# A change to a kernel

A Trainium2 kernel in raw Bass. Each change is traced through the code before it is run; then its result is given, and at the end why.

## The inputs

From the reference program:

~~~python
D_MODEL = 2048
BATCH = 1
SEQ = 512
DEPTH = 1
DEC_BATCH = 8
DEC_SEQ = 8
PAST_LEN = 4096
PAGE_SIZE = 128
MIX_WIDTH = D_MODEL
LRU_WIDTH = MIX_WIDTH // 2
LRU_HEADS = 8
LRU_BLOCK = LRU_WIDTH // LRU_HEADS
LRU_C = 8.0
CONV_W = 4
DN_WIDTH = MIX_WIDTH - LRU_WIDTH
DN_HEADS = 8
DN_DK = 128
DN_DV = DN_WIDTH // DN_HEADS
DN_KEY = DN_HEADS * DN_DK
DN_CONV_CH = 2 * DN_KEY + DN_WIDTH
DN_CHUNK = 64
IN_COLS = 2 * LRU_WIDTH + DN_CONV_CH + DN_WIDTH + 2 * DN_HEADS
PEER_HEADS = 8
PEER_NKEYS = 128
PEER_N_EXPERTS = PEER_NKEYS * PEER_NKEYS
PEER_QDIM = 256
PEER_HALF = PEER_QDIM // 2
PEER_TOPK = 16
PEER_BLOCK = 128
NORM_EPS = 1e-6
kernel_name = 'hymba_rglru_gdn_peer_adaln_step'
~~~

The reference program's inputs, by name, type and shape:

~~~text
x_prompt: float32 [1, 512, 2048]
x_sample: float32 [8, 8, 2048]
state_lru_conv: float32 [1, 8, 3, 1024]
state_lru_h: float32 [1, 8, 1024]
state_dn_conv: float32 [1, 8, 3, 3072]
state_dn_S: float32 [1, 8, 8, 128, 128]
c_prompt: float32 [1, 2048]
c_sample: float32 [8, 2048]
w_ada: float32 [1, 2048, 12288]
b_ada: float32 [1, 12288]
norm_mix_w: float32 [1, 2048]
norm_ffn_w: float32 [1, 2048]
w_in: float32 [1, 2048, 6160]
lru_conv_w: float32 [1, 4, 1024]
lru_conv_b: float32 [1, 1024]
lru_wa: float32 [1, 8, 128, 128]
lru_ba: float32 [1, 1024]
lru_wx: float32 [1, 8, 128, 128]
lru_bx: float32 [1, 1024]
lru_lambda: float32 [1, 1024]
dn_conv_w: float32 [1, 4, 3072]
dn_A_log: float32 [1, 8]
dn_dt_bias: float32 [1, 8]
dn_norm_w: float32 [1, 128]
w_out: float32 [1, 2048, 2048]
peer_wq: float32 [1, 2048, 2048]
peer_subkeys: float32 [1, 8, 2, 128, 128]
peer_u: float32 [1, 16384, 2048]
peer_v: float32 [1, 16384, 2048]
final_norm_w: float32 [2048]
~~~

## The kernel

This version passes the check below. Parts that the changes do not touch are left out, as marked.

~~~python
from contextlib import ExitStack
import numpy as np
import concourse.bass as bass
from concourse import mybir
ALU = mybir.AluOpType
ACT = mybir.ActivationFunctionType
AX = mybir.AxisListType
F32 = mybir.dt.float32
F32R = mybir.dt.float32r
U32 = mybir.dt.uint32
P = 128
D = 2048
KT = D // P
# ... lines 14 to 17 left out
HT = T // 2
NC = 1 + NB
H = 8
# ... lines 21 to 31 left out
HALF = 8 * P
# ... lines 33 to 86 left out
class Nth:
    def __init__(self, c, i=0, per=0):
        self.c, self.i, self.per = c, i, per
        self.n = c + i * per
        self.slot = c % 4
        assert per % 4 == 0
    def plus(self, j):
        return Nth(self.c + j, self.i, self.per)
# ... lines 95 to 99 left out
def build(nc, a):
    stack = ExitStack()
    with stack:
# ... lines 103 to 120 left out
        raw_at = base[0]
        raw = sb("raw", [P, 2, HALF])
        whi = sb("whi", [P, 4, HALF], F32R)
# ... lines 124 to 131 left out
        after = base[0]
# ... lines 133 to 139 left out
        whole_halves = [(act_hi, act_lo, slice(th * HT, (th + 1) * HT)) for th in range(2)]
        parted = [(hi_s, lo_s, slice(0, SPT)), (hi_d, lo_d, slice(0, DT))]
        gps = ps("gps", [P, 4, NBANK])
# ... lines 143 to 149 left out
        W = Sems()
        W.loaded0, W.loaded1, W.hi, W.lo, W.used = sems(stack, "w_loaded0", "w_loaded1", "w_hi", "w_lo", "w_used")
        W.lo_dve, = sems(stack, "w_lo_dve")
        w_row = sems(stack, *(f"w_row{n}" for n in range(RING)))
        W.act_steps, W.dve_steps = sems(stack, "w_act_steps", "w_dve_steps")
        act_total, dve_total = [0], [0]
        W.loaded2, W.loaded3 = sems(stack, "w_loaded2", "w_loaded3")
        w_loaded = [W.loaded0, W.loaded1, W.loaded2, W.loaded3]
        raws = [raw[:, 0, :], raw[:, 1, :]]
        N_SHARED = 2 + 12 * H + 2 * KT + 4 * H + 18
        N_DEEP = N_SHARED - 2
        def by_dve(k):
            return k.c >= N_SHARED - 1 and k.slot == 3
        def lo_done(k):
            m = k.c - N_SHARED
            if by_dve(k):
                return W.lo_dve, m // 4 + 2 + k.i * (k.per // 4)
            if m < -4 or m < 0 and isinstance(k.n, int):
                return W.lo, k.n + 1
            return W.lo, N_SHARED + m // 4 * 3 + m % 4 + 1 + k.i * (k.per // 4 * 3)
        def deep(k):
            return k.c >= N_DEEP
        def raw_at(k):
            return (k.c - N_DEEP) % 4 if deep(k) else k.c % 2
        def raw_of(k):
            return raws[raw_at(k)]
        def loads(k):
            if not deep(k):
                return 16 * (k.c // 2 + 1) + k.i * (8 * k.per)
            before = N_DEEP // 2 if raw_at(k) < 2 else 0
            return 16 * (before + (k.c - N_DEEP) // 4 + 1) + k.i * (4 * k.per)
        def load_half(sp, src, k):
            if k.c >= N_DEEP + 2:
                sp.wait_ge(*lo_done(k.plus(-4)))
            elif not (isinstance(k.n, int) and k.n < 2):
                sp.wait_ge(*lo_done(k.plus(-2)))
            sp.dma_start(raw_of(k), src).then_inc(w_loaded[raw_at(k)], 16)
        def split_hi(act, k):
            act.wait_ge(w_loaded[raw_at(k)], loads(k))
            if not (isinstance(k.n, int) and k.n < 4):
                act.wait_ge(W.used, k.n - 3)
            act.copy(whi[:, k.slot, :], raw_of(k)).then_inc(W.hi, 1)
        def split_lo(pool, k):
            pool.wait_ge(W.hi, k.n + 1)
            pool.tensor_tensor(wlo[:, k.slot, :], raw_of(k), whi[:, k.slot, :].bitcast(F32),
                               ALU.subtract).then_inc(W.lo, 1)
        def split_lo_dve(dve, k):
            dve.wait_ge(W.hi, k.n + 1)
            dve.tensor_tensor(wlo[:, k.slot, :], raw_of(k), whi[:, k.slot, :].bitcast(F32),
                              ALU.subtract).then_inc(W.lo_dve, 1)
        def gemm_dense(pe, k, half, bank):
            pe.wait_ge(*lo_done(k))
            for kk in range(8):
                kt = half * 8 + kk
                hi, lo = (w[:, k.slot, kk * P:(kk + 1) * P] for w in (whi, wlo))
                for n, (w, x) in enumerate(((hi, hi_d), (hi, lo_d), (lo, hi_d))):
# ... lines 206 to 212 stand in the diff
                kt = half * 8 + kk
                if ready:
                    ready(pe, kt)
                hi, lo = (w[:, k.slot, kk * P:(kk + 1) * P] for w in (whi, wlo))
                for n, (w, part) in enumerate(((hi, 0), (hi, 1), (lo, 0))):
                    for th in range(2):
# ... lines 219 to 226 stand in the diff
        def samples(ap):
            return ap[:, TP:T].rearrange("p (b s) -> p b s", b=NB)
        def padded(ap, first, count):
            return ap[:, SB0:SB0 + NB * SP].rearrange("p (b s) -> p b s", b=NB)[:, :, first:first + count]
        ctx0 = stack.enter_context(ExitStack())
        S = Sems()
        S.consts, S.x, S.c, S.silu, S.ones = sems(ctx0, "p0_consts", "p0_x", "p0_c", "p0_silu", "p0_ones")
        S.sq, S.sqpe, S.stat, S.cs_hi, S.cs_lo = sems(ctx0, "p0_sq", "p0_sqpe", "p0_stat", "p0_cs_hi", "p0_cs_lo")
        S.rows, S.tr, S.added, S.pair = sems(ctx0, "p0_rows", "p0_tr", "p0_added", "p0_pair")
        s_wada = sems(ctx0, "p0_wada0", "p0_wada1", "p0_wada2", "p0_wada3")
        S.hi, S.lo_dve, S.lo_pool, S.used = sems(ctx0, "p0_hi", "p0_lo_dve", "p0_lo_pool", "p0_used")
        at2 = [after]
        gcol = sb("gcol", [P, H, NTT], at=at2)
        sp16 = sb("sp16", [P, H], at=at2)
        p3at = at2[0]
        lam = sb("lam", [P, H], at=at2)
        headv = sb("headv", [P, 2], at=at2)
        big = [sb(f"big{n}", [P, T], at=at2) for n in range(6)]
        small = [sb(f"small{n}", [P, H], at=at2) for n in range(5)]
        rowT = sb("rowT", [P, 4, T], at=at2)
        at0 = [act_at]
        KQ = 4
        wada = sb("wada", [P, 4, KQ, NBANK], at=at0)
        wada_hi = sb("wada_hi", [P, 4, KQ, NBANK], F32R, at=at0)
        at0 = [at2[0]]
        xT = sb("xT", [P, KT, T], at=at0)
        rB = sb("rB", [P, T], at=at0)
        amod = sb("amod", [P, KT, NC], at=at0)
        tmp = sb("tmp", [P, 4, T], at=at0)
        arow = sb("arow", [P, 2, NBANK], at=at0)
        ct = sb("ct", [P, KT, NC], at=at0)
        cs = sb("cs", [P, KT, NC], at=at0)
        sq = sb("sq", [P, 2, T], at=at0)
        csr = sb("csr", [P, KT, 2 * NC], F32R, at=at0)
        pair = sb("pair", [P, NC], at=at0)
        wada_lo = [sb(f"wada_lo{n}", [P, KQ, NBANK], F32R, at=[at]) for n, at in enumerate(
            (p3at, p3at + KQ * NBANK * 4, act_at + 8 * KQ * NBANK * 4, wlo_at + 2 * HALF * 4))]
        NGA = 6 * D // NBANK
        ON_POOL = 1
        ON_DVE = (0, 2, 3)
        def wada_lo_done(g, q):
            if q == ON_POOL:
                return S.lo_pool, g + 1
            return S.lo_dve, g * 3 + (ON_DVE.index(q) + 1)
        with nc.Block() as block:
            @block.sync
            def _(sp):
                sp.dma_start(const[:, :], a["consts"]).then_inc(S.consts, 16)
                sp.dma_start(vecs[:, :], a["vecs"]).then_inc(S.consts, 16)
                sp.dma_start(ct[:, :, :], a["c_t"]).then_inc(S.c, 16)
# ... lines 277 to 285 left out
                for n in range(2):
                    load_half(sp, a["w_ba"][n], Nth(n))
            def wada_rest(eng, g, q, sem):
                eng.wait_ge(S.hi, g * 4 + (q + 1))
                eng.tensor_tensor(wada_lo[q][:, :, :], wada[:, q], wada_hi[:, q].bitcast(F32), ALU.subtract).then_inc(sem, 1)
            @block.gpsimd
            def _(pool):
# ... lines 293 to 295 left out
                for n in range(2):
                    split_lo(pool, Nth(n))
            @block.scalar
            def _(act):
# ... lines 300 to 309 left out
                def wada_rounded(g):
                    for q in range(4):
                        act.wait_ge(s_wada[q], g * 16 + 16)
                        if not (isinstance(g, int) and g == 0):
                            act.wait_ge(S.used, g * 4 + (q - 3))
                        act.copy(wada_hi[:, q], wada[:, q]).then_inc(S.hi, 1)
# ... lines 316 to 324 left out
                for n in range(2):
                    split_hi(act, Nth(n))
            @block.tensor
            def _(pe):
# ... lines 329 to 337 left out
                pe.wait_ge(S.pair, 1)
                def products(g, slot):
                    if not (isinstance(g, int) and g < 2):
                        pe.wait_ge(S.rows, g - 1)
                    for q in range(4):
                        pe.wait_ge(*wada_lo_done(g, q))
                        for kk in range(KQ):
                            k = q * KQ + kk
                            pe.matmul(gps[0:2 * NC, slot, :], csr[:, k, :], wada_hi[:, q, kk, :],
                                      start=(k == 0), stop=False)
                            m = pe.matmul(gps[0:2 * NC, slot, :], csr[:, k, :], wada_lo[q][:, kk, :],
                                          start=False, stop=(k == KT - 1))
                        m.then_inc(S.used, 1)
                def turn(g, slot):
# ... lines 352 to 354 left out
                    for c in range(4):
                        m = pe.matmul(gps[:, 2 + slot, c * NC:(c + 1) * NC], arow[0:2 * NC, slot, c * P:(c + 1) * P],
                                      pair[0:2 * NC, :], start=True, stop=True)
# ... lines 358 to 368 left out
            def _(dve):
# ... lines 370 to 372 left out
                dve.tensor_tensor(pair[0:2 * NC, :], ident[0:2 * NC, 0:NC], ident[0:2 * NC, NC:2 * NC],
                                  ALU.add).then_inc(S.pair, 1)
# ... lines 375 to 377 left out
                def copy_row(g, slot):
                    dve.wait_ge(S.used, g * 4 + 4)
                    if not (isinstance(g, int) and g < 2):
                        dve.wait_ge(S.tr, g - 1)
                    dve.tensor_copy(arow[0:2 * NC, slot, :], gps[0:2 * NC, slot, :]).then_inc(S.rows, 1)
                def add_bias(g, slot):
                    dve.wait_ge(S.tr, g + 1)
                    turned = gps[:, 2 + slot, 0:4 * NC].rearrange("p (c n) -> p c n", n=NC)
# ... lines 386 to 388 left out
                def group(g, slot):
                    wada_rest(dve, g, 0, S.lo_dve)
                    if not isinstance(g, int) or g >= 1:
                        copy_row(g - 1, 1 - slot)
                    wada_rest(dve, g, 2, S.lo_dve)
                    if not isinstance(g, int) or g >= 2:
                        add_bias(g - 2, slot)
# ... lines 396 to 406 left out
        M.h, M.hi, M.lo_dve, M.lo_pool = sems(stack, "mod_h", "mod_hi", "mod_lo_dve", "mod_lo_pool")
        M.scales, M.normed, M.prompt = sems(stack, "mod_scales", "mod_normed", "mod_prompt")
        def modulate(before, src, rstd, amod, tmp, weight, shift, scale, layout):
            per = len(layout)
            on_dve = [k for k in range(KT) if k % 3 != 0]
            def rest(eng, k, sem):
                for hi, lo, cols in layout:
                    eng.tensor_tensor(lo[:, k, :], tmp[:, k % 4, cols], hi[:, k, :].bitcast(F32),
# ... lines 415 to 419 left out
            def dve_part(dve):
# ... lines 421 to 425 left out
                for k in range(KT + 2):
# ... lines 427 to 436 left out
                    if k - 2 in on_dve:
                        dve.wait_ge(M.hi, before + per * (k - 1))
                        rest(dve, k - 2, M.lo_dve)
            def act_part(act):
                act.wait_ge(M.scales, before // KT + 1)
                for k in range(KT):
# ... lines 443 to 448 left out
                    for hi, lo, cols in layout:
                        act.copy(hi[:, k, :], t[:, cols]).then_inc(M.hi, 1)
            def pool_part(pool):
                for k in range(KT):
                    if k not in on_dve:
                        pool.wait_ge(M.hi, before + per * (k + 1))
# ... lines 455 to 459 left out
        with ExitStack() as c2:
# ... lines 461 to 466 left out
            with nc.Block() as block:
                @block.sync
                def _(sp):
                    sp.dma_start(lam[:, :], a["lam_t"]).then_inc(S.in_, 16)
                    sp.dma_start(headv[0:H, :], a["head_v"]).then_inc(S.in_, 16)
                    for n in range(2 * AHEAD + 2):
                        load_half(sp, a["w_in"][n], Nth(2 + n))
# ... lines 474 to 477 left out
                def _(pool):
                    first_h[2](pool)
                    for n in range(2 * AHEAD + 2):
                        split_lo(pool, Nth(2 + n))
                @block.tensor
                def _(pe):
                    for n in range(2):
                        m = gemm_part(pe, Nth(n), n, 1, 0, 8, first_h[3])
                    pe.matmul(dps[:, 3, 0:1], ones[:, :], ones[:, 0:1], start=True, stop=True).then_inc(S.mm, 1)
                    for tile in range(AHEAD):
# ... lines 488 to 490 left out
                        for half in range(2):
                            gemm_part(pe, Nth(2 + 2 * tile + half), half, tile, 0, 8)
# ... lines 493 to 499 left out
                def _(act):
# ... lines 501 to 503 left out
                    for n in range(2):
                        split_hi(act, Nth(2 + n))
# ... lines 506 to 513 left out
                    for n in (4, 5):
                        split_hi(act, Nth(n))
# ... lines 516 to 522 left out
                    for n in range(6, 2 * AHEAD + 4):
                        split_hi(act, Nth(n))
# ... lines 525 to 603 left out
        N4 = 2 + 12 * H
        MIXES = 5
        mixin = sb("mixin", [P, KT, T], at=[after - KT * T * 4])
        with ExitStack() as c3:
            S = Sems()
            S.mix, S.mixhi, S.mixlo, S.mixlast = sems(c3, "p3_mix", "p3_mixhi", "p3_mixlo", "p3_mixlast")
# ... lines 610 to 614 left out
            S.evq, S.evk, S.evv, S.evz, S.cvq = sems(c3, "p3_evq", "p3_evk", "p3_evv", "p3_evz", "p3_cvq")
            S.cvk, S.cvv, S.slq = sems(c3, "p3_cvk", "p3_cvv", "p3_slq")
            S.rowsl, S.sq, S.nrm, S.invn, S.prod = sems(c3, "p3_rowsl", "p3_sq", "p3_nrm", "p3_invn", "p3_prod")
            S.gram, S.mind, S.expd, S.ktk, S.uinit = sems(c3, "p3_gram", "p3_mind", "p3_expd", "p3_ktk", "p3_uinit")
            S.tini, S.tcop, S.lm, S.qlev, S.qcop = sems(c3, "p3_tini", "p3_tcop", "p3_lm", "p3_qlev", "p3_qcop")
            S.dlev, S.upd, S.xs, S.rts, S.rtt = sems(c3, "p3_dlev", "p3_upd", "p3_xs", "p3_rts", "p3_rtt")
            S.rcs, S.vsm, S.vms, S.ats, S.oss = sems(c3, "p3_rcs", "p3_vsm", "p3_vms", "p3_ats", "p3_oss")
            S.dss0, S.dss1, S.sup0, S.sup1, S.rp = sems(c3, "p3_dss0", "p3_dss1", "p3_sup0", "p3_sup1", "p3_rp")
            S.rcp, S.vp, S.vcp, S.op, S.sup = sems(c3, "p3_rcp", "p3_vp", "p3_vcp", "p3_op", "p3_sup")
            S.ocp, S.osq, S.onrm, S.oinv, S.oout = sems(c3, "p3_ocp", "p3_osq", "p3_onrm", "p3_oinv", "p3_oout")
            S.sload, S.stcl, S.o_out, S.st_out, S.sst_out = \
                sems(c3, "p3_sload", "p3_stcl", "p3_o_out", "p3_st_out", "p3_sst_out")
            S.conv_out, = sems(c3, "p3_conv_out")
            spent_outs = range(S.mix.num, S.conv_out.num + 1)
            NL = LEVELS - 1
            SLOTS = 48
            def do_turns(eng, body, sem=None, total=None, steps=0):
                ch = Chain(eng, sem, total or [0])
                body(0, None, ch)
                with eng.Fori(1, H - 1) as i:
                    ch.enter(i - 1, steps)
                    body(i, i - 1, ch)
                ch.leave(H - 2)
                body(H - 1, H - 2, ch)
                body(None, H - 1, ch)
            def head_half(h, j):
                return Nth(2 + 12 * h + j) if isinstance(h, int) else Nth(2 + j, h, 12)
            def prefetched(h, j):
                return isinstance(h, int) and h == 0 and j < 2 * AHEAD + 2
            with nc.Block() as block:
                @block.sync
                def _(sp):
                    def body(h, g, ch):
                        A, B = h is not None, g is not None
                        for j in range(12):
                            if j == 2 and A:
                                if not isinstance(h, int) or h:
                                    sp.wait_ge(S.cvv, h)
                                    sp.wait_ge(S.scan, h)
                                sp.dma_start(pack[:, :], row(a["pack"], h)).then_inc(S.pack, 16)
                            if j == 1 and B:
                                sp.wait_ge(S.sst_out, g * 16 + 16)
                                sp.dma_start(sst[:, :, :], a["dn_s"][:, bass.ds(g, 1)].rearrange(
                                    "b h p v -> p (b h) v")).then_inc(S.sload, 16)
                            if A and not prefetched(h, j):
                                load_half(sp, row(a["w_in"], h * 12 + j), head_half(h, j))
                            if j == 9 and A:
                                sp.wait_ge(S.lruout, h + 1)
                                sp.dma_start(row(mixD, h), gy[:, :]).then_inc(S.lrust, 16)
                                sp.dma_start(row(a["lru_h_t"], h), hlast[:, :]).then_inc(S.lrust, 16)
                                if B:
                                    sp.wait_ge(S.prod, g + 1)
                                r = rowsD[h:h + 1] if isinstance(h, int) else rowsD[bass.ds(h, 1)]
                                sp.dma_start(rows[:, :, :].rearrange("p r t -> p (r t)"),
# ... lines 669 to 674 stand in the diff
                    for k in range(0, KT - 1, MIXES):
# ... lines 676 to 682 stand in the diff
                    def body(h, g, ch):
                        if h is not None:
                            for j in range(12):
# ... lines 686 to 711 stand in the diff
                                        if not isinstance(h, int) or h:
                                            pe.wait_ge((S.evv, S.evz)[tile], h)
                                    else:
                                        pe.wait_ge((S.sigr, S.sigi, S.evq, S.evk)[tile - 2], h + 1)
                                if later or tile >= AHEAD:
                                    gemm_part(pe, head_half(h, tile * 2 + part // 4), part // 4, pair, part % 4 * 2, 2)
                            if e == 3 and B:
                                pe.wait_ge(S.sq, g + 1)
                                for n in range(2):
                                    for th in range(2):
                                        m = pe.matmul(dps[:, 2 * n + th, 0:HT], ones[:, :],
                                                      sqs[:, n, th * HT:(th + 1) * HT], start=True, stop=True)
                                m.then_inc(S.nrm, 1)
                            if e == 9 and B:
                                pe.wait_ge(S.prod, g + 1)
                                for t in range(NTT):
                                    n = CH if t < NCH else TS
                                    c = slice(t * CH, t * CH + n)
                                    o = (dps[:, 0, c], dps[:, 1, c], dps[:, 3, c]) if t < NCH else (
                                        dps[0:TS, 2, 0:TS], dps[0:TS, 2, TS:2 * TS], dps[0:TS, 2, 2 * TS:2 * TS + P])
                                    pe.matmul(o[0], kc[:, c], kb[:, c], start=True, stop=True)
                                    pe.matmul(o[1], kc[:, c], qc[:, c], start=True, stop=True)
                                    m = pe.transpose(o[2], kgd[:, c], ident)
                                m.then_inc(S.gram, 1)
                            if e == 14 and A:
                                pe.wait_ge(S.convx, h + 1)
                                pe.wait_ge(S.evx, h + 1)
                                for th in range(2):
                                    m = pe.matmul(gps[:, th, 0:CONVW // 2], pack[:, 116:244],
                                                  xc[:, th * (CONVW // 2):(th + 1) * (CONVW // 2)], start=True, stop=True)
                                m.then_inc(S.gr, 1)
                            if e == 12 and B:
                                pe.wait_ge(S.uinit, g + 1)
                                pe.wait_ge(S.ktk, g + 1)
                                for t in range(NCH):
                                    c = slice(t * CH, (t + 1) * CH)
                                    pe.transpose(dps[:, 0, c], um[:, c], ident)
                                pe.transpose(dps[0:TS, 3, 0:TS], um[0:TS, TP:T], const[0:TS, 0:TS]).then_inc(S.tini, 1)
                            if e == 13 and B:
                                pe.wait_ge(S.sload, g * 16 + 16)
                                pe.wait_ge(S.tcop, g + 1)
                                for b in range(NB):
                                    m = pe.matmul(dps[:, 3, 192 + b * 16:192 + (b + 1) * 16], sst[:, b, :],
                                                  nkq[:, b, :, :], start=True, stop=True)
                                m.then_inc(S.xs, 1)
                            for l in range(1, LEVELS):
                                if e == 12 + 3 * (l - 1) + 2 and B:
                                    pe.wait_ge(S.lm, g * (LEVELS - 1) + l)
                                    if l == 1:
                                        pe.wait_ge(S.rts, g + 1)
# ... lines 762 to 836 left out
                def _(act):
                    def split(h, j):
                        split_hi(act, head_half(h, j))
                    def body(h, g, ch):
# ... lines 841 to 843 left out
                        def tile_done(tile):
                            act.wait_ge(W.used, head_half(h, 2 * tile + 1).n + 1)
# ... lines 846 to 862 left out
                        for e in range(SLOTS):
# ... lines 864 to 937 left out
                            if e == 40 and A:
                                evacuate(4, 1, (S.cvq, h + 1), S.evv)
# ... lines 940 to 967 left out
                        if A:
# ... lines 969 to 973 left out
                            act.activation(zc[:, HT:T], gps[:, 3, 0:HT], ACT.Silu).then_inc(S.evz, 1)
# ... lines 975 to 982 left out
                def _(dve):
# ... lines 984 to 990 left out
                    def body(h, g, ch):
# ... lines 992 to 997 left out
                        def conv(n, pad, out, ready, done, bias=None):
                            src = pads[:, pad, :]
                            dve.wait_ge(ready, h + 1)
# ... lines 1001 to 1019 left out
                        for e in range(SLOTS):
# ... lines 1021 to 1147 left out
                                conv(0, 1, e2, S.evq, S.cvq)
                            if e == 34 and A:
                                conv(1, 0, em, S.evk, S.cvk)
                            for t in range(NCH):
                                if e == 32 + 4 * t and B:
                                    dve.wait_ge(S.vp, g * NCH + t + 1)
                                    dve.tensor_copy(vn[:, 0, :], dps[:, 1, 0:P]).then_inc(S.vcp, 1)
                                if e == 33 + 4 * t and B:
                                    dve.wait_ge(S.op, g * NCH + t + 1)
                                    stt(st[:, :], st[:, :], eglast[:, t:t + 1], dps[:, 3, 0:P], ALU.mult,
                                        ALU.add).then_inc(S.sup, 1)
                                    dve.wait_ge(S.sup, g * NCH + t + 1)
                            if e == 42 and A:
                                dve.wait_ge(S.slq, h + 1)
                                conv(2, 1, e2, S.evv, S.cvv)
                            if e == 47 and B:
                                dve.wait_ge(S.oinv, g + 1)
                                dve.wait_ge(S.ocp, g + 1)
                                ch(stt(kb[:, :], kb[:, :], dnw, sqs[:, 1, :], ALU.mult, ALU.mult))
                                tt(kb[:, :], kb[:, :], zc, ALU.mult).then_inc(S.oout, 1)
                                dve.wait_ge(S.oout, g + 1)
                    do_turns(dve, body, W.dve_steps, dve_total, DVE_STEPS_A_TURN)
                    dve.wait_ge(S.mixlast, 1)
                    dve.tensor_tensor(act_lo[:, KT - 1, :], kb[:, :], act_hi[:, KT - 1, :].bitcast(F32),
                                      ALU.subtract).then_inc(S.mixlo, 1)
        N5 = N4 + 2 * KT
        X = Sems()
        X.saved, = sems(stack, "x_saved")
        at4 = [after]
        x1T = sb("x1T", [P, KT, T], at=at4)
        rB2 = sb("rB2", [P, T], at=at4)
        amod2 = sb("amod2", [P, KT, NC], at=at4)
        tmp2 = sb("tmp2", [P, 4, T], at=at4)
        p5at = at4[0]
        xin = sb("xin", [P, 2, T], at=at4)
        sq4 = sb("sq4", [P, 2, T], at=at4)
        def halves2(t):
            return t.rearrange("p (a t) -> p a t", a=2)
        def square_sums(pe, S, sq, m, first, last, banks=dps):
            pe.wait_ge(S.sq, m + 1)
            for th in range(2):
                r = pe.matmul(banks[:, th, 0:HT], ones[:, :], sq[:, th * HT:(th + 1) * HT], start=first, stop=last)
            r.then_inc(S.sqpe, 1)
        with ExitStack() as c4:
            S = Sems()
            S.xl0, = sems(c4, "p4_xl0")
            S.xl1, S.x1, S.sq, S.sqpe = sems(c4, "p4_xl1", "p4_x1", "p4_sq", "p4_sqpe")
            s_xl = [S.xl0, S.xl1]
            with nc.Block() as block:
                @block.sync
# ... lines 1198 to 1205 stand in the diff
                            if j < 2:
                                sp.wait_ge(S.x1, i * 2 + (j - 1))
                                sp.dma_start(xin[:, j, :], a["x_t"][:, bass.ds(i * 2 + j, 1), :].rearrange(
                                    "p k t -> p (k t)")).then_inc(s_xl[j], 16)
                    for n in range(2):
                        load_half(sp, a["w_q"][n], Nth(N5 + n))
                    sp.wait_ge(S.x1, KT)
                    sp.dma_start(x1D, x1T[:, :, :]).then_inc(X.saved, 16)
# ... lines 1214 to 1221 stand in the diff
                    for n in range(2):
                        split_hi(act, Nth(N5 + n))
                    act.wait_ge(S.sqpe, KT)
                    ch(act.activation(halves2(rB2[:, :]), dps[:, 0:2, 0:HT], ACT.Ln, bias=eps[:, :], scale=1.0 / D))
                    ch(act.activation(rB2[:, :], rB2[:, :], ACT.Exp, scale=-0.5))
                @block.gpsimd
# ... lines 1228 to 1235 stand in the diff
                    for n in range(2):
                        split_lo(pool, Nth(N5 + n))
                @block.tensor
                def _(pe):
                    def tile(m, k, pair):
                        if not (isinstance(m, int) and m < 2):
# ... lines 1242 to 1249 stand in the diff
                        square_sums(pe, S, sq4[:, 1, :], i * 2 - 1, False, False)
                        tile(i * 2 + 1, Nth(N4 + 2, i, 4), 1)
                        square_sums(pe, S, sq4[:, 0, :], i * 2, False, False)
                    square_sums(pe, S, sq4[:, 1, :], KT - 1, False, True)
                @block.vector
                def _(dve):
                    ch = Chain(dve, W.dve_steps, dve_total)
                    def residual(m, i, s):
                        n = N4 + 2 * s + 2
                        dve.wait_ge(W.used, n + i * 4)
                        dve.wait_ge(s_xl[s], i * 16 + 16)
                        at = bass.ds(m, 1)
                        x1 = x1T[:, at, :].rearrange("p k t -> p (k t)")
                        gate = modT[:, bass.ds(m + 2 * KT, 1), :].rearrange("p k n -> p (k n)")
                        pr = 2 * s
                        last = gps[:, pr + 1, TP - HT:HT].rearrange("p (b s) -> p b s", b=NB)
                        ch(dve.tensor_tensor(samples(x1), last, bc(gate[:, 1:NC].unsqueeze(2), [P, NB, NS]), ALU.mult))
                        ch(dve.tensor_tensor(x1[:, TP:T], x1[:, TP:T], xin[:, s, TP:T], ALU.add))
                        ch(dve.scalar_tensor_tensor(x1[:, 0:HT], gps[:, pr, 0:HT], gate[:, 0:1], xin[:, s, 0:HT],
                                                    ALU.mult, ALU.add))
                        dve.scalar_tensor_tensor(x1[:, HT:TP], gps[:, pr + 1, 0:TP - HT], gate[:, 0:1],
                                                 xin[:, s, HT:TP], ALU.mult, ALU.add).then_inc(S.x1, 1)
                        dve.wait_ge(S.x1, m + 1)
                        if not (isinstance(m, int) and m < 2):
                            dve.wait_ge(S.sqpe, m - 1)
                        dve.tensor_tensor(sq4[:, s, :], x1, x1, ALU.mult).then_inc(S.sq, 1)
                    residual(0, 0, 0)
                    residual(1, 0, 1)
                    with dve.Fori(1, KT // 2) as i:
                        ch.enter(i - 1, 6)
                        residual(i * 2, i, 0)
                        residual(i * 2 + 1, i, 1)
                    ch.leave(KT // 2 - 1)
        second_h = modulate(KT, x1T, rB2, amod2, tmp2, normw[1], 3 * KT, 4 * KT, two_layouts)
        N7 = N5 + 4 * H
        EARLY = 2
        at5 = [after]
        clo = sb("clo", [P, EARLY, NG, DT], F32R, at=at5)
        early = sb("early", [P, EARLY, NG, DT], at=[after])
        spi = sb("spi", [P, NST, H * TOPK], U32, at=at5)
        spg = sb("spg", [P, NST, H * TOPK], at=at5)
        xrow = sb("xrow", [P, D], at=at5)
        p7at = at5[0]
        identr = sb("identr", [P, P], F32R, at=[const_at + C_LEVEL * 4])
        rows4 = dps.rearrange("p b n -> p (b n)")
        slots = sb("slots", [P, NTT, 3, H * TOPK], at=at5)
        p6at = at5[0]
        at5 = [p5at]
        qt = sb("qt", [P, 2, T], at=at5)
        keys = sb("keys", [P, 2, NKEY], at=at5)
# ... lines 1300 to 1316 left out
        with ExitStack() as c5:
# ... lines 1318 to 1335 left out
            with nc.Block() as block:
                @block.sync
                def _(sp):
                    def body(h):
                        for j in range(4):
                            if not prefetched(h, j):
                                load_half(sp, row(a["w_q"], h * 4 + j), wq_half(h, j))
# ... lines 1343 to 1348 left out
                    for n in range(8 * EARLY):
                        load_half(sp, a["u"][n], Nth(N7 + n))
                    for n in range(2):
                        load_half(sp, a["v"][n], Nth(N7 + 8 * EARLY + n))
                @block.gpsimd
                def _(pool):
                    def body(h):
                        for j in range(4):
                            if not prefetched(h, j):
                                split_lo(pool, wq_half(h, j))
                    second_h[2](pool)
                    head_turns(pool, body)
                    for n in range(8 * EARLY + 2):
                        split_lo(pool, Nth(N7 + n))
                @block.tensor
                def _(pe):
# ... lines 1365 to 1375 left out
                    def body(h):
                        later = not isinstance(h, int) or h > 0
                        for s in range(2):
                            if later:
                                pe.wait_ge(S.qev, h * 2 + (s - 1))
                            for half in range(2):
                                gemm_part(pe, wq_half(h, 2 * s + half), half, s, 0, 8,
# ... lines 1383 to 1389 left out
                    def to_rows(tile):
                        for kt in range(KT):
                            o = rows4[:, kt * P:(kt + 1) * P]
                            pe.matmul(o, hi_s[:, kt, tile * P:(tile + 1) * P], identr[:, :], start=True, stop=False)
                            m = pe.matmul(o, lo_s[:, kt, tile * P:(tile + 1) * P], identr[:, :], start=False, stop=True)
# ... lines 1395 to 1399 left out
                    for c in range(EARLY * NG):
# ... lines 1401 to 1405 left out
                        for half in range(2):
                            gemm_dense(pe, Nth(N7 + 2 * c + half), half, c % 2)
                @block.scalar
                def _(act):
# ... lines 1410 to 1416 left out
                    def body(h):
                        later = not isinstance(h, int) or h > 0
                        for s in range(2):
                            for j in (2 * s + 2, 2 * s + 3):
                                split_hi(act, wq_half(h, j))
                            act.wait_ge(W.used, wq_half(h, 2 * s + 1).n + 1)
# ... lines 1423 to 1439 left out
                    for j in (2, 3):
                        split_hi(act, Nth(N7 + j))
# ... lines 1442 to 1445 left out
                    for c in range(EARLY * NG):
                        if c:
                            for j in (2 * c + 2, 2 * c + 3):
                                split_hi(act, Nth(N7 + j))
                        act.wait_ge(W.used, N7 + 2 * c + 2)
# ... lines 1451 to 1457 left out
                def _(dve):
# ... lines 1459 to 1474 left out
                    def body(h):
# ... lines 1476 to 1482 left out
                        for out, first, second in (
                                (cand[:, :, 0:WIDE], topv[:, :, 0, 0:4], topv[:, :, 1, :]),
                                (cand[:, :, WIDE:NCAND], topv[:, :, 0, 4:TOPK], topv[:, :, 1, 0:NARROW])):
                            both = [P, NTT, first.shape[2], second.shape[2]]
                            m = dve.tensor_tensor(out.rearrange("p t (a b) -> p t a b", b=both[3]),
                                                  bc(first.unsqueeze(3), both), bc(second.unsqueeze(2), both), ALU.add)
# ... lines 1489 to 1534 left out
        used_last, used = {}, {}
        for n in range(NSP):
            if n == RING0:
                free[0:0] = range(RING0, RING)
            slot = free.pop(0)
            if n != LAST0:
                free.append(slot)
            row_slot.append(slot)
            row_before.append(used_last.get(slot))
            used[slot] = used.get(slot, 0) + 1
            row_turn.append(used[slot])
            used_last[slot] = n
# ... lines 1547 to 1562 left out
        with ExitStack() as c6:
            S = Sems()
            S.tr, S.trev, S.first, S.apool, S.advec = sems(c6, "p6_tr", "p6_trev", "p6_first", "p6_apool", "p6_advec")
            S.b, S.mm, S.ev, S.out0, S.out1 = sems(c6, "p6_b", "p6_mm", "p6_ev", "p6_out0", "p6_out1")
            s_out = [S.out0, S.out1]
            with nc.Block() as block:
# ... lines 1569 to 1621 left out
                def _(pool):
# ... lines 1623 to 1625 left out
                    with pool.Fori(0, NGB // 4) as i:
                        for o in range(1, OCTS, 2):
                            pool.wait_ge(S.first, i * (OCTS // 2) + (o + 1) // 2)
                            times_gate(pool, o, tokens(i, o)).then_inc(S.apool, 1)
                @block.vector
                def _(dve):
# ... lines 1632 to 1638 left out
                    with dve.Fori(0, NGB // 4) as i:
                        ch.enter(i, OCTS // 2)
                        for o in range(OCTS):
                            dve.wait_ge(S.mm, i * QUADS + (2 * o + 2))
                            m = compare(ga[:, o % 2], 0, tokens(i, o))
                            if o % 2:
                                m.then_inc(S.first, 1)
# ... lines 1646 to 1668 left out
        with ExitStack() as c7:
# ... lines 1670 to 1716 left out
            with nc.Block() as block:
                @block.sync
                def _(sp):
# ... lines 1720 to 1725 left out
                    def A(g, buf, k, after):
                        for j in range(2 * NG):
                            if j == 0:
                                load_gates(g, buf)
                            if j < 6:
                                load_half(sp, row(a["u"], g * 8 + (j + 2)), k.plus(j + 2))
                            else:
                                load_half(sp, row(a["v"], g * 8 + (j - 6 - 8)), after.plus(j - 6))
                    def B(g, buf, k, after):
                        for s in range(8):
                            if s < 6:
                                load_half(sp, row(a["v"], g * 8 + (s + 2)), k.plus(s + 2))
                            elif not isinstance(g, int):
                                load_half(sp, row(a["u"], g * 8 + (s - 6 + 16)), after.plus(s - 6))
                            elif after is not None:
                                load_half(sp, row(a["v"], g * 8 + (s - 6 + 8)), after.plus(s - 6))
                            if isinstance(g, int) and after is not None and s >= 4:
                                sp.wait_ge(W.used, N7 + 16 * NGRP - 16)
# ... lines 1744 to 1750 left out
                def _(pool):
# ... lines 1752 to 1758 left out
                    def lo(k):
                        if not by_dve(k):
                            split_lo(pool, k)
# ... lines 1762 to 1780 left out
                def _(pe):
# ... lines 1782 to 1790 left out
                    def A(g, buf, k, after):
                        for c in range(NG):
                            pe.wait_ge(S.clo, g * NG + (c - 1))
                            for half in range(2):
                                gemm_dense(pe, k.plus(2 * c + half), half, c % 2)
                    def B(g, buf, k, after):
# ... lines 1797 to 1800 left out
                        for s in range(8):
# ... lines 1802 to 1804 left out
                            slot = k.plus(s).slot
                            for dt in range(2):
                                pe.wait_ge(S.acc, g * KT + (2 * s + dt + 1))
                                for c in range(NG):
                                    cols = slice(c * 2 * P + dt * P, c * 2 * P + (dt + 1) * P)
                                    for n, (w, x) in enumerate(((whi, chi), (whi, clo), (wlo, chi))):
                                        m = pe.matmul(gps[:, 2 + dt, 0:DT], w[:, slot, cols], x[:, buf, c, :],
                                                      start=(c == 0 and n == 0), stop=(c == NG - 1 and n == 2))
                                m.then_inc((S.vd, W.used)[dt], 1)
# ... lines 1814 to 1823 left out
                def _(act):
                    def A(g, buf, k, after):
                        for c in range(NG):
                            for j in (2 * c + 2, 2 * c + 3):
                                split_hi(act, k.plus(j) if j < 8 else after.plus(j - 8))
                            act.wait_ge(W.used, k.plus(2 * c + 1).n + 1)
# ... lines 1830 to 1833 left out
                    def B(g, buf, k, after):
                        for s in range(8):
                            if s < 6:
                                split_hi(act, k.plus(s + 2))
                            elif after is not None:
                                split_hi(act, after.plus(s - 6))
# ... lines 1840 to 1857 left out
                def _(dve):
# ... lines 1859 to 1914 left out
                    def B(g, buf, k, after):
                        dve.wait_ge(S.acc, g * KT + 2)
                        for s in range(8):
                            for dt in range(2):
                                if dt == 0:
                                    dve.wait_ge(S.vd, g * 8 + (s + 1))
                                else:
                                    dve.wait_ge(W.used, k.plus(s).n + 1)
# ... lines 1923 to 1983 left out
def layout(i):
# ... lines 1985 to 2019 left out
    return {
# ... lines 2021 to 2034 left out
        "w_out": halves(np_("w_out")[0]),
# ... lines 2036 to 2072 left out
~~~

## The check

Each version is built for the chip and then run in the instruction-level simulator with its race detector on. The run must end, and the outputs must be finite and agree with the reference within bounds. A version can fail by a data race, a semaphore race, a deadlock, NaN or inf, wrong values, a read of memory that it has not written, or a refusal by the build. The simulator fills memory that was never written with NaN and refuses most reads of bytes that still belong to an earlier tile.

## Change 1, to the kernel above

~~~diff
--- before.py
+++ after.py
@@ -206,7 +206,7 @@
                     m = pe.matmul(gps[:, bank, 0:DT], w, x[:, kt, :],
                                   start=(kt == 0 and n == 0), stop=(kt == KT - 1 and n == 2))
             m.then_inc(W.used, 1)
-        def gemm_part(pe, k, half, pair, first, count, ready=None, parts=whole_halves):
+        def gemm_part(pe, k, half, pair, first, count, ready=None, parts=whole_halves, used=1):
             if first == 0:
                 pe.wait_ge(W.lo, k.n + 1)
             for kk in range(first, first + count):
@@ -219,8 +219,8 @@
                         cols = parts[th][2]
                         m = pe.matmul(gps[:, 2 * pair + th, 0:cols.stop - cols.start], w, parts[th][part][:, kt, cols],
                                       start=(kt == 0 and n == 0), stop=(kt == KT - 1 and n == 2))
-            if first + count == 8:
-                m.then_inc(W.used, 1)
+            if first + count == 8 and used:
+                m.then_inc(W.used, used)
             return m
         def bc(ap, shape):
             return ap.broadcast_to(list(shape))
@@ -669,6 +669,8 @@
                                              r.rearrange("h r t -> h (r t)").broadcast_to([P, 4 * T])
                                              ).then_inc(S.rowsl, 16)
                     do_turns(sp, body)
+                    for n in range(2):
+                        load_half(sp, a["w_out"][n], Nth(N4 + n))
                     sp.wait_ge(W.used, N4)
                     sp.wait_ge(S.lrust, 32 * H)
                     sp.wait_ge(S.o_out, 16 * H)
@@ -676,7 +678,7 @@
                         sp.dma_start(mixin[:, k:k + MIXES, :], mixD[k:k + MIXES].rearrange("k p t -> p k t")
                                      ).then_inc(S.mix, 16)
                         sp.wait_ge(S.mix, 16 * (k // MIXES + 1))
-                    for n in range(2):
+                    for n in range(2, 4):
                         load_half(sp, a["w_out"][n], Nth(N4 + n))
                 @block.gpsimd
                 def _(pool):
@@ -686,26 +688,40 @@
                                 if not prefetched(h, j):
                                     split_lo(pool, head_half(h, j))
                     do_turns(pool, body)
+                    def w_out_half(n):
+                        k = Nth(N4 + n)
+                        pool.wait_ge(w_loaded[raw_at(k)], loads(k))
+                        pool.wait_ge(W.used, k.n - 3)
+                        pool.tensor_copy(whi[:, k.slot, :], raw_of(k)).then_inc(W.hi, 1)
+                        split_lo(pool, k)
+                    for n in range(2):
+                        w_out_half(n)
                     for k in range(KT - 1):
                         pool.wait_ge(S.mix, 16 * (k // MIXES + 1))
                         pool.tensor_copy(act_hi[:, k, :], mixin[:, k, :]).then_inc(S.mixhi, 1)
                         pool.wait_ge(S.mixhi, k + 1)
                         pool.tensor_tensor(act_lo[:, k, :], mixin[:, k, :], act_hi[:, k, :].bitcast(F32),
                                            ALU.subtract).then_inc(S.mixlo, 1)
-                    for n in range(2):
-                        k = Nth(N4 + n)
-                        pool.wait_ge(w_loaded[raw_at(k)], loads(k))
-                        pool.wait_ge(W.used, k.n - 3)
-                        pool.tensor_copy(whi[:, k.slot, :], raw_of(k)).then_inc(W.hi, 1)
-                        split_lo(pool, k)
+                    for n in range(2, 4):
+                        w_out_half(n)
                 @block.tensor
                 def _(pe):
+                    def mixed(pe, kt):
+                        pe.wait_ge(S.mixlo, kt + 1)
+                    def out_ahead(n):
+                        m, kt = n // 8, n % 8 * 2
+                        if n % 8 == 0:
+                            pe.wait_ge((S.evv, S.evz)[m], H)
+                        gemm_part(pe, Nth(N4 + 2 * m + kt // 8), kt // 8, m, kt % 8, min(2, KT - 1 - kt), mixed,
+                                  used=1 - m)
                     def body(h, g, ch):
                         A, B = h is not None, g is not None
                         later = not isinstance(h, int) or h > 0
                         for e in range(SLOTS):
                             tile, part = e // 8, e % 8
                             pair = tile % 2
+                            if not A and 14 <= e < 30:
+                                out_ahead(e - 14)
                             if A:
                                 if part == 0:
                                     if tile < 2:
@@ -1198,8 +1214,6 @@
                 def _(sp):
                     for n in range(2):
                         sp.dma_start(xin[:, n, :], a["x_t"][:, n, :]).then_inc(s_xl[n], 16)
-                    for n in range(2, 4):
-                        load_half(sp, a["w_out"][n], Nth(N4 + n))
                     with sp.Fori(1, KT // 2) as i:
                         for j in range(4):
                             load_half(sp, row(a["w_out"], i * 4 + j), Nth(N4 + j, i, 4))
@@ -1214,8 +1228,6 @@
                 @block.scalar
                 def _(act):
                     ch = Chain(act, W.act_steps, act_total)
-                    for j in (2, 3):
-                        split_hi(act, Nth(N4 + j))
                     with act.Fori(1, KT // 2) as i:
                         for j in range(4):
                             split_hi(act, Nth(N4 + j, i, 4))
@@ -1228,8 +1240,6 @@
                 def _(pool):
                     pool.sem_clear(spent)
                     pool.sem_clear(spent_outs)
-                    for j in (2, 3):
-                        split_lo(pool, Nth(N4 + j))
                     with pool.Fori(1, KT // 2) as i:
                         for j in range(4):
                             split_lo(pool, Nth(N4 + j, i, 4))
@@ -1242,8 +1252,8 @@
                             pe.wait_ge(S.x1, m - 1)
                         for half in range(2):
                             gemm_part(pe, k.plus(half), half, pair, 0, 8)
-                    tile(0, Nth(N4), 0)
-                    tile(1, Nth(N4 + 2), 1)
+                    for m in range(2):
+                        gemm_part(pe, Nth(N4 + 2 * m + 1), 1, m, 7, 1, used=1 + m)
                     square_sums(pe, S, sq4[:, 0, :], 0, True, False)
                     with pe.Fori(1, KT // 2) as i:
                         tile(i * 2, Nth(N4, i, 4), 0)
~~~

### Trace

1. Hunks, in order.
 - `gemm_part` gains `used=1`, and its increment becomes `then_inc(W.used, used)` when `used` is nonzero.
 - Sync, phase 3: w_out halves 0 and 1 load right after `do_turns`; halves 2 and 3 load after the mix DMAs. This touches raw and W.loaded0/1.
 - Pool, phase 3: `w_out_half(0..1)` runs before the mix loop and `w_out_half(2..3)` after it. This touches whi, wlo, W.hi and W.lo.
 - PE, phase 3: `out_ahead(0..15)` at e = 14..29 of the turn with h None, on gps banks 0 to 3, waiting on S.evv, S.evz, W.lo and S.mixlo.
 - Phase 4: the load, split_hi and split_lo of halves 2 and 3 are removed. The two `tile` calls become single-kt pieces with `used` 1 and 2.

2. Constants: H = 8, KT = 16, N4 = 98. W.used stands at 98 after all w_in halves. The w_out halves 98, 99, 100, 101 take slots 2, 3, 0, 1.

3. `out_ahead` by hand.
 - n=0: m 0, kt 0, half 98, first 0, count 2.
 - n=3: kt 6, first+count 8, used 1, so W.used becomes 99.
 - n=4: kt 8, half 99, first 0.
 - n=7: kt 14, first 6, `min(2, 1)` = 1, so the sum is 7 and nothing is incremented.
 - n=8: m 1, half 100. n=11 reaches 8 with `used=0`, so no increment.
 - n=15 again stops at kt 14.
 Phase 4 then runs kt 15 for m 0 (first 7, W.used 100) and for m 1 (`used=2`, W.used 102). The total is N4 + 4, as before.

4. Do the readers of W.used get the right meaning? `residual(0)` waits for 100, after kt 15 of banks 0/1. `residual(1)` waits for 102, after banks 2/3. For slot reuse, half 102 waits for 99, and slot 2 is free because half 98 has finished. Half 103 waits for 100, when half 99 is done. Halves 104 and 105 wait for 101 and 102, both met only by the jump to 102, when halves 100 and 101 are done. Withholding half 100's increment only delays reuse. All of these increments come from PE, whose matmuls complete in program order.

5. Is an increment of 2 legal? The Trainium skill overview says that compute semaphores increment by 1; it does not say that the builder refuses another amount. `then_inc` takes an amount, and the DMAs here pass 16. This stays a residual risk; no printed line shows a refusal.

6. Accumulation. `start` is true only at kt 0, n 0 for each bank, and `stop` falls at kt 15. The groups stay open over the block boundary. Every printed matmul for the B side of a turn targets dps; the gps gate matmul at e == 14 needs A, and phase 4's sums use `banks=dps`. The "PSUM — Partial Sum Buffer" page says the bits persist until another `first_mm` in that bank and quadrant, and none of the printed lines issues one. Lines 762 to 836 are left out.

7. Are the gps banks drained first? Tile 0 of a later turn waits `(S.evv, S.evz)[tile]` at h; `out_ahead` waits the same pair at H = 8. evz rides on the last evacuation of bank 3, on in-order ScalarE. Both happen in the body with h = 7, so nothing in the last turn is needed for them.

8. Weight inputs. `load_half(98)` waits for W.lo 97, the last reader of raw 0; half 99 waits for 98. Pool waits for the loads, then W.used 95 and 96; slots 2 and 3 were last used by halves 94 and 95. Halves 100 and 101 wait for 97 and 98, for slots 0 and 1. The load of 100 waits for W.lo 99, which pool now reaches before the mix loop, so sync is not held. The Pool increment of W.hi to 99 follows its own wait for W.hi 98 in `split_lo(97)`, so all ScalarE increments came before it.

9. Every half is guarded on PE: `first == 0` occurs at n = 0, 4, 8, 12, waiting for W.lo 99, 100, 101, 102. The phase 4 pieces have first 7 and skip the wait, but PE passed those values earlier.

10. Activations. `mixed` waits `S.mixlo >= kt + 1`, at most 15, exactly what the pool loop over `KT - 1` gives. kt 15, written by the tail through `mixlast`, is read only in phase 4, after the block. Overwriting act_hi/act_lo still follows sync's `wait_ge(W.used, N4)`, before the mix DMAs.

11. Deadlock question: PE at e = 14 now needs S.mixlo, hence S.mix, hence sync's waits for W.used 98, S.lrust 256 and `S.o_out` 128. W.used is complete. lrust has two DMAs per head, all issued in turns with h. Does o_out 128 need head 7, whose `oout` comes only at e == 47? Its increments are left out. The mix loop skips row 15, and head 7's result goes from kb directly through `mixlast`. The analogous `sp.wait_ge(S.sst_out, g * 16 + 16)` precedes the load of head g's own state, so that count runs one store ahead of finished heads. An o_out count of eight by the same scheme would end with head 6. As kb is rewritten before `S.prod`, which PE awaits at e == 9, head 6's store would be out by then. This is an inference and the chief hang risk.

12. Other parts of that cycle: sync's last body needs sst_out 128 before sload, and PE already needs sload at e == 13. Pool's body does nothing when h is None. The load of half 100 comes after the mixes and needs only W.lo 99. Nothing printed there needs PE past e = 14.

13. Does mixin overlap the early wlo writes? mixin is the last KT*T*4 bytes before `after`, the size of one act tensor. The wada tiles at act_at span two such tensors. If act_lo ends at `after`, mixin lies on act_lo in place and wlo is apart. Lines 124 to 131 are left out, so the order of wlo and act is not proven. If wlo came last, the mix DMA would hit slots 2 and 3; no printed line shows that.

14. Removed phase 4 work: halves 100 and 101 are loaded and split in phase 3 before the block ends, because PE consumes them there. `sem_clear(spent_outs)` covers mixlo and evv, yet no phase 4 instruction waits on them. The Fori counts (W.hi, W.lo, loads) carry on from 102.

15. Weighing: counts, slots and banks all close. The riskiest new access is PE reading act_hi/act_lo in mid-turn, closed by `pe.wait_ge(S.mixlo, kt + 1)`. What remains is the unseen o_out schedule (a hang), the unseen wlo placement, and the increment of 2. The forecast is a pass.

Verdict before the run: it passes the check (chance of passing: 79 in 100).

### Result

The version passed the check. It also gave the right result on a Trainium2 chip.

## Why change 1 passed

A near version failed with a data race:

~~~text
PsumBankConflict: PSUM bank conflict (core 0): DVE READ(gps) and the earlier PE WRITE(gps) both use PSUM bank 1, partitions 0-31, and nothing orders them: the earlier instruction is PE instruction #6921 and engine DVE is only synchronized with PE instructions through #6915.
Prior Instruction I-6113 :  PE Matmult out=[dt.float32@gps_set+512:[[2048, 128], [1, 288]]] in=[dt.float32r@act_hi_57_set+8928:[[9216, 128], [1, 288]], dt.float32r@wlo_56_set+3968:[[4096, 128], [1, 128]]] start_tensor_calc=False stop_tensor_calc=True tile_size=(128, 128) tile_position=(0, 0)  update:S[w_used]++1
[cut]
~~~

From that version to this one:

~~~diff
--- before.py
+++ after.py
@@ -207,5 +207,5 @@
                                   start=(kt == 0 and n == 0), stop=(kt == KT - 1 and n == 2))
             m.then_inc(W.used, 1)
-        def gemm_part(pe, k, half, pair, first, count, ready=None, parts=whole_halves):
+        def gemm_part(pe, k, half, pair, first, count, ready=None, parts=whole_halves, used=1):
             if first == 0:
                 pe.wait_ge(W.lo, k.n + 1)
@@ -220,6 +220,6 @@
                         m = pe.matmul(gps[:, 2 * pair + th, 0:cols.stop - cols.start], w, parts[th][part][:, kt, cols],
                                       start=(kt == 0 and n == 0), stop=(kt == KT - 1 and n == 2))
-            if first + count == 8:
-                m.then_inc(W.used, 1)
+            if first + count == 8 and used:
+                m.then_inc(W.used, used)
             return m
         def bc(ap, shape):
@@ -713,5 +713,6 @@
                         if n % 8 == 0:
                             pe.wait_ge((S.evv, S.evz)[m], H)
-                        gemm_part(pe, Nth(N4 + 2 * m + kt // 8), kt // 8, m, kt % 8, min(2, KT - 1 - kt), mixed)
+                        gemm_part(pe, Nth(N4 + 2 * m + kt // 8), kt // 8, m, kt % 8, min(2, KT - 1 - kt), mixed,
+                                  used=1 - m)
                     def body(h, g, ch):
                         A, B = h is not None, g is not None
@@ -1253,5 +1254,5 @@
                             gemm_part(pe, k.plus(half), half, pair, 0, 8)
                     for m in range(2):
-                        gemm_part(pe, Nth(N4 + 2 * m + 1), 1, m, 7, 1)
+                        gemm_part(pe, Nth(N4 + 2 * m + 1), 1, m, 7, 1, used=1 + m)
                     square_sums(pe, S, sq4[:, 0, :], 0, True, False)
                     with pe.Fori(1, KT // 2) as i:
~~~

The weak point is what `W.used` means once the output matmuls are split over two blocks. `residual(0, 0, 0)` reads gps banks 0 and 1 after `dve.wait_ge(W.used, n + i * 4)` with n = 98 + 2 = 100. This wait is sound only if the 100th increment comes no earlier than half 99's, on kt 15.

The near version added 1 whenever a half ended. PE order was then half 98 (99), half 100 in `out_ahead` (100), half 99 (101), half 101 (102). Half 100 met DVE's wait before kt 15 of tile 0 was issued.

The message fits. The write is to bank 1, `act_hi` offset 8928 = 15·576 + 288 (kt 15, second half) and `wlo` offset 3968 = 3·1024 + 7·128 (slot 3, kk 7). That is half 99's last matmul, carrying `w_used++1`. The DVE read is likely `last` in `residual`; the message does not name the instruction.

Here `used=1 - m` silences half 100, and `used=1 + m` adds 2 after half 101, so the values run 99, 100, 102. The same silence protects slot 3: half 103's split waits for 100, which in the near version did not cover half 99's kt 15. That second hazard was not run as a separate fault.

The rule, that a count must stand for the finished work its waiter needs, comes from the code and the message.

The trace in hindsight. The forecast was right. Step 4 decided it, with step 3's counts: `residual(0)` waits for 100, now reached by half 99's kt 15, and `residual(1)` for 102.

One phrase in step 4 is false: "Withholding half 100's increment only delays reuse". It also keeps 100 from arriving before half 99 finishes; the near version shows the conflict otherwise.

Step 5's doubt about an increment of 2 is settled by the build and by the chip run. Step 11 guessed the `o_out` schedule and step 13 the placement of `mixin` against wlo; both rested on left-out lines. The pass shows no hang and no detected overlap, without proving the guessed mechanism.

To carry over. When accumulation groups are split and interleaved across a block boundary while sharing one counting semaphore, list the increments in the new issue order and check which unit of work each waited value, for PSUM reads and for slot reuse, now stands for.
